# A change to a kernel

A Trainium2 kernel in Tile. Each change is traced through the code before it is run; then its result is given, and at the end why.

## The inputs

From the reference program:

~~~python
D_MODEL = 2048
BATCH = 1
SEQ = 256
DEPTH = 1
N_META = 16
SB_HEADS = 8
SB_HEAD_DIM = D_MODEL // 16
SB_WIDTH = SB_HEADS * SB_HEAD_DIM
POOL_WINDOWS = (2, 4, 8, 16)
POOL_GROUPS = len(POOL_WINDOWS)
POOL_WIDTH = D_MODEL // 2
POOL_GROUP_DIM = POOL_WIDTH // POOL_GROUPS
Q_BLOCK = 128
RMS_EPS = 1e-6
IN_SIZES = (SB_WIDTH, SB_WIDTH, SB_WIDTH, SB_WIDTH, POOL_WIDTH, POOL_WIDTH, D_MODEL, D_MODEL)
IN_COLS = sum(IN_SIZES)
CHUNK = 64
RET_HEADS = 8
RET_DK = D_MODEL // 16
RET_DV = D_MODEL // RET_HEADS
GDN_HEADS = 16
GDN_DK = D_MODEL // GDN_HEADS
GDN_DV = D_MODEL // GDN_HEADS
CONV_K = 4
XATTN_HEADS = 4
XATTN_DH = D_MODEL // XATTN_HEADS
MEM_TOKENS = 256
D_FF = 4 * D_MODEL
ROPE_THETA = 10000.0
NORM_EPS = 1e-6
GDN_QKV = 2 * GDN_HEADS * GDN_DK + GDN_HEADS * GDN_DV
IN_SPLITS = (RET_HEADS * RET_DK, RET_HEADS * RET_DK, RET_HEADS * RET_DV, RET_HEADS * RET_DV,
             GDN_QKV, GDN_HEADS, GDN_HEADS, GDN_HEADS * GDN_DV, D_MODEL, D_MODEL)
def setup_inputs(seed=0):
    out = dict(first_inputs(seed))
    for name, value in second_inputs(seed + 1).items():
        if name != "x":
            out[name + "_2"] = value
    return out
def setup_inputs(seed=0):
    import zlib
    import numpy as np
    out = dict(_drawn_inputs(seed))
    spreads = {}
    factors = {'norm_gain': 4.155,
     'norm_mix_g_2': 3.348,
     'ret_gn_g_2': 8.0,
     'gdn_norm_g_2': 8.0,
     'norm_x_g_2': 8.0,
     'norm_mem_g_2': 8.0,
     'norm_ffn_g_2': 13.912,
     'norm_final_g_2': 7.729}
    for name, (base, spread) in spreads.items():
        noise = np.random.default_rng([zlib.crc32(name.encode()), seed]).standard_normal(out[name].shape)
        drawn = base * np.exp(spread * noise) if base else spread * noise
        out[name] = jnp.asarray(drawn.astype(out[name].dtype))
    for name, factor in factors.items():
        out[name] = (out[name] * factor).astype(out[name].dtype)
    return out
~~~

## The kernel

This version passes the check below. Parts that the changes do not touch are left out, as marked.

~~~python
import math
from collections import defaultdict
from contextlib import ExitStack
import numpy as np
import concourse.bass as bass
import concourse.tile as tile
from concourse import mybir
F32 = mybir.dt.float32
F32R = mybir.dt.float32r
I32 = mybir.dt.int32
AF = mybir.ActivationFunctionType
ALU = mybir.AluOpType
# ... lines 13 to 15 left out
P = 128
D = 2048
KB = 16
SEQ = 256
META = 16
# ... lines 21 to 27 stand in the diff
        self.kind, self.w, self.c0, self.ncols, self.kblks = kind, w, c0, ncols, kblks
        self.act, self.evac, self.tokens = act, evac, tokens
        self.kper = CH // ncols
        self.nch = kblks // self.kper
        self.ps = None
        self.late = 0
class Kern:
    def __init__(self, tc, a, ctx, dbg=None):
        self.tc, self.nc, self.a, self.dbg = tc, tc.nc, a, dbg
        nc = tc.nc
        self.V, self.S, self.G, self.T, self.Q, self.QS = nc.vector, nc.scalar, nc.gpsimd, nc.tensor, nc.sync, nc.sync
        self.sb = ctx.enter_context(tc.tile_pool(name="sb", bufs=1))
        self.pm = ctx.enter_context(tc.tile_pool(name="pm", bufs=4, space=PSUM))
# ... lines 41 to 60 stand in the diff
        return self.sb.tile([P, n], F32, tag="tiny" if n <= 8 else "tinyL", bufs=48 if n <= 8 else 4, name=self.nm(s))
    def bank(self):
        return self.pside.tile([P, 512], F32, tag="side", name=self.nm("side"))
    def tt(self, out, x, y, op, eng=None):
        (eng or self.V).tensor_tensor(out=out, in0=x, in1=y, op=op)
    def mul(self, out, x, y, eng=None):
        self.tt(out, x, y, ALU.mult, eng)
    def add(self, out, x, y, eng=None):
        self.tt(out, x, y, ALU.add, eng)
    def stt(self, out, x, s, y, op0, op1):
        self.V.scalar_tensor_tensor(out=out, in0=x, scalar=s, in1=y, op0=op0, op1=op1)
    def ts(self, out, x, s1, s2, op0, op1=None):
        if op1 is None:
# ... lines 74 to 76 left out
    def act(self, out, x, f, scale=1.0, bias=0.0, accum=None):
        if accum is None:
            self.S.activation(out, x, f, bias=bias, scale=scale)
        else:
            self.S.activation(out, x, f, bias=bias, scale=scale, accum_out=accum)
    def mm(self, out, l, r, start=True, stop=True):
        self.T.matmul(out, l, r, start=start, stop=stop)
    def tr(self, out, x, n):
        self.T.transpose(out, x, self.ident[:n, :n])
    def powm(self, out, x, n, e=None):
        self.tt(out, x, self.mhalf[: x.shape[0], :n], ALU.pow, self.G)
    def dump(self, name, ap):
# ... lines 89 to 95 stand in the diff
        if overlap and len(groups) >= 2:
            g0, g1 = groups[:2]
            groups = groups[2:]
            e0 = (g0.nch * 3) // 4
            e1 = (g1.nch * 3) // 4
            for g, lo, hi in ((g0, 0, e0), (g1, 0, e1), (g0, e0, g0.nch), (g1, e1, g1.nch)):
                seq += [(g, i) for i in range(lo, hi)]
        for g in groups:
            seq += [(g, i) for i in range(g.nch)]
        return seq
    def load(self, ch):
        g, i = ch[:2]
        raw = self.sb.tile([P, CH], F32, tag="raw", bufs=N_RAW, name=self.nm("raw"))
        k0 = i * g.kper
        src = g.w[k0 * P : (k0 + g.kper) * P, g.c0 : g.c0 + g.ncols].rearrange("(k p) n -> p k n", p=P)
        self.Q.dma_start(raw.rearrange("p (k n) -> p k n", k=g.kper), src)
        return raw
    def upper(self, raw):
        hi = self.sb.tile([P, CH], F32R, tag="whi", bufs=N_HI, name=self.nm("whi"))
        self.S.copy(hi, raw)
        return raw, hi
    def lower(self, raw, hi):
        lo = self.sb.tile([P, CH], F32R, tag="wlo", bufs=N_LO, name=self.nm("wlo"))
        self.tt(lo, raw, hi.bitcast(F32), ALU.subtract)
        return hi, lo
    def product(self, g, i, hi, lo):
        n = g.ncols
        if g.ps is None:
            nb = 2 if g.kind == "S" else n // P
            g.ps = [self.pm.tile([P, 512], F32, tag="main", name=self.nm("main")) for _ in range(nb)]
        t0, t1 = g.tokens
        for part in range(2):
            for kk in range(g.kper):
                k = i * g.kper + kk
                xh, xl = g.act(k)
                first, last = part == 0 and k == 0, part == 1 and k == g.kblks - 1
                if g.kind == "S":
                    wh, wl = hi[:, kk * n : (kk + 1) * n], lo[:, kk * n : (kk + 1) * n]
                    for tb in range(2):
                        s = slice(t0 + tb * P, t0 + (tb + 1) * P)
                        if part == 0:
                            self.mm(g.ps[tb], xh[:, s], wh, first, False)
# ... lines 138 to 140 left out
                else:
                    for b in range(n // P):
                        s = slice(kk * n + b * P, kk * n + (b + 1) * P)
                        o = g.ps[b][:, : t1 - t0]
                        if part == 0:
                            self.mm(o, hi[:, s], xh[:, t0:t1], first, False)
                            self.mm(o, hi[:, s], xl[:, t0:t1], False, False)
                        else:
                            self.mm(o, lo[:, s], xh[:, t0:t1], False, last)
    def lane(self, gen, parity):
        self.lanes.append([gen, parity])
    def advance(self, which=None):
        for ln in list(self.lanes):
            if which is None or ln[1] == which or ln[1] == 2:
# ... lines 155 to 158 left out
    def run(self, seq):
        n = len(seq)
        raws, his, parts = {}, {}, {}
        seen = [0, 0, 0]
        def ahead(kind, j):
            while seen[kind] <= min(j, n - 1):
                c = seen[kind]
                seen[kind] += 1
                if kind == 0:
                    raws[c] = self.load(seq[c])
                elif kind == 1:
                    his[c] = self.upper(raws.pop(c))
                else:
                    parts[c] = self.lower(*his.pop(c))
# ... lines 173 to 179 left out
        for i in range(n):
# ... lines 181 to 185 left out
            if done is not None:
                done.evac(done.ps)
                done = None
            g, ch = seq[i]
            self.product(g, ch, *parts.pop(i))
            if ch == g.nch - 1:
                if g.late:
# ... lines 193 to 206 stand in the diff
        nc, V, G, a = self.nc, self.V, self.G, self.a
        self.S.preload_act_table_set("exp_and_others")
        self.ident = self.c("ident", [P, P])
# ... lines 210 to 228 left out
    def gains(self):
        a, Q = self.a, self.Q
# ... lines 231 to 233 left out
        Q.dma_start(st0, a["norm_gain"][0].rearrange("(k p) -> k p", p=P))
        ps = self.bank()
        self.tr(ps[:, :16], st0, 16)
        self.V.tensor_copy(self.gT0, ps[:, :16])
        def rest():
            r = 0
            for n, rows in (("norm_mix_g_2", 16), ("norm_x_g_2", 16), ("norm_mem_g_2", 16), ("norm_ffn_g_2", 16),
                            ("pool_scale", 8)):
                Q.dma_start(st[r : r + rows, :], a[n][0].rearrange("(k p) -> k p", p=P))
                self.gcol[n] = r
                r += rows
            yield
            yield
            ps = self.bank()
            self.tr(ps[:, :72], st, 72)
            self.V.tensor_copy(self.gT, ps[:, :72])
            self.ts(self.gT[:, 64:72], self.gT[:, 64:72], 0.5, None, ALU.mult)
        return rest
# ... lines 252 to 254 left out
    def conv_weights(self):
        a, Q = self.a, self.Q
# ... lines 257 to 259 left out
        for i in range(2):
            Q.dma_start(sts[i], rows[i * 96 : (i + 1) * 96, :])
        yield
        yield
        ps = self.bank()
# ... lines 265 to 267 left out
    def rope_tables(self):
        a, Q, V = self.a, self.Q, self.V
        pi_ = self.A("posi", dt=I32)
        Q.dma_start(pi_, a["positions_2"][0:1, :].to_broadcast([P, SEQ]))
        rc = self.c("ropec", [P, 2])
        Q.dma_start(rc, a["rope_const"])
        ang = self.B("ang", SEQ)
        n1 = self.B("n1", SEQ)
# ... lines 276 to 279 left out
        for span in (1024.0, 1.0):
            c = 2.0 * math.pi * span
            self.ts(n1, ang, 1.0 / c, magic, ALU.mult, ALU.add)
            self.ts(n1, n1, magic, None, ALU.subtract)
            rest = c
            for _ in range(3):
                m, e = math.frexp(rest)
                part = math.ldexp(round(m * 4096.0) / 4096.0, e)
                rest -= part
                self.stt(ang, n1, -part, ang, ALU.mult, ALU.add)
# ... lines 290 to 297 stand in the diff
        self.act(self.cosT, n1, AF.Sin)
        self.ts(self.sinT, self.sinT, rc[:, 1:2], None, ALU.mult)
        self.dump("cosT", self.cosT)
        self.dump("sinT", self.sinT)
    def rstd(self, out, ss, n, scale=1.0 / D, eps=1e-6, p=P):
        t = self.tiny("rs", n)
        self.ts(t[:p], ss, scale, eps, ALU.mult, ALU.add)
        self.powm(out, t[:p], n)
    def sumcols(self, out, parts, p=P):
        self.V.tensor_reduce(out=out, in_=parts, axis=AX.X, op=ALU.add)
    def bcast(self, out, cols):
        dgs = []
        for col, p in cols:
            dg = self.A("dg", P)
            self.ts(dg[:p, :p], self.ident[:p, :p], col, None, ALU.mult)
            dgs.append((dg, p))
# ... lines 314 to 318 left out
                o += p
            self.V.tensor_copy(out, ps[:, :o])
        self.at(1, product)
# ... lines 322 to 327 stand in the diff
            for tb in range(2):
                self.tr(ps[:, tb * P : (tb + 1) * P], nat[tb][:, j * P : (j + 1) * P], P)
            mk = self.W if wide else self.A
            hi, lo = mk("thi", dt=F32R), mk("tlo", dt=F32R)
            s = scale if gain is None else self.gain(gain, k0 + j)
            self.split_from(ps[:, :SEQ], s, hi, lo)
            store[k0 + j] = (hi, lo)
    def block1(self):
        a, Q, V, S, T = self.a, self.Q, self.V, self.S, self.T
        x, meta = a["x"][0], a["meta_tokens"]
        self.xn = [[None] * 4, [None] * 4]
        self.ss = self.c("ss", [P, 12])
        self.hT = {}
        metas = []
        self.metas = []
        for c in range(4):
# ... lines 344 to 350 stand in the diff
        for tb in range(2):
            self.Q.dma_start(self.xn[tb][c], x[tb * P : (tb + 1) * P, sl])
        self.Q.dma_start(self.metas[c], meta[:, sl])
    def block1_turn(self, c):
        for j in range(4):
            k = c * 4 + j
            ps = self.bank()
            for tb in range(2):
                self.tr(ps[:, META + tb * P : META + (tb + 1) * P], self.xn[tb][c][:, j * P : (j + 1) * P], P)
            self.tr(ps[:, :META], self.metas[c][:, j * P : (j + 1) * P], META)
            hi, lo = self.A("hhi", 272, F32R), self.A("hlo", 272, F32R)
            self.split_from(ps[:, :272], self.gain("norm_gain", k), hi, lo)
            self.hT[k] = (hi, lo)
    def norm1(self, c):
        self.V.memset(self.ss, 0.0) if c == 0 else None
        jk = self.B("junk")
        self.act(jk[:META], self.metas[c], AF.Square, accum=self.ss[:META, 8 + c : 9 + c])
        jk = self.B("junk")
        self.act(jk, self.xn[0][c], AF.Square, accum=self.ss[:, c : c + 1])
        jk = self.B("junk")
        self.V.tensor_tensor_reduce(out=jk, in0=self.xn[1][c], in1=self.xn[1][c], op0=ALU.mult, op1=ALU.add,
                                    scale=1.0, scalar=0.0, accum_out=self.ss[:, 4 + c : 5 + c])
# ... lines 373 to 378 left out
        self.at(1, self.norm1b)
# ... lines 380 to 384 left out
    def groups1(self):
# ... lines 386 to 391 left out
        def gate(store, tag):
# ... lines 393 to 417 left out
        def evv(b0):
            def evac(ps):
# ... lines 420 to 424 left out
                def later():
                    for b in range(2):
                        pb = self.bank()
                        self.tr(pb[:META, :P], ts_[b][:, :META], P)
                        for j in range(2):
                            self.tr(pb[:, (j + 1) * P : (j + 2) * P], ts_[b][:, META + j * P : META + (j + 1) * P], P)
                        vn = self.B("vN")
                        S = self.S
                        S.copy(vn[:META, :P], pb[:META, :P])
                        S.copy(vn[:, P : 3 * P], pb[:, P : 3 * P])
                        self.vN[b0 + b] = vn
# ... lines 436 to 483 left out
        self.act(th, t, AF.Tanh, scale=0.5)
# ... lines 485 to 488 left out
    def attention(self, heads):
        for h in heads:
# ... lines 491 to 544 left out
            hi, lo = hl[:, 0:256], hl[:, 256:512]
# ... lines 546 to 549 left out
    def pooling(self):
# ... lines 551 to 553 left out
        for j in range(8):
# ... lines 555 to 564 left out
            while w < 2 ** (g + 1):
                t = self.A("win", 272)
                lo = 2 * w - 1
                self.add(t[:, lo:272], cur[:, lo:272], cur[:, lo - w : 272 - w], self.G)
# ... lines 569 to 572 left out
            self.stt(t, cur[:, META:272], 1.0 / w, u[:, META:272], ALU.mult, ALU.subtract)
            pooled[j] = t
            yield
        while len(self.sgp) < 8 or len(self.oA) < 8:
            yield
        sgp = {}
        for j in range(8):
            self.silu2(sgp, j, self.sgp.pop(j))
            if j % 2:
                yield
        while len(sgp) < 8:
            yield
        for g in range(4):
            for d in range(2):
# ... lines 587 to 591 left out
                self.stt(o, ps[:, :256], self.gain("pool_scale", j), sgp.pop(j), ALU.mult, ALU.mult)
                hi, lo = self.A("ohi", dt=F32R), self.A("olo", dt=F32R)
                self.S.copy(hi, o)
                self.tt(lo, o, hi.bitcast(F32), ALU.subtract)
                self.oP[j] = (hi, lo)
                yield
    def groups_out1(self):
        gs = []
        self.y = [[None] * 4, [None] * 4]
        self.h2T = {}
        self.ssa = self.c("ssa", [P, 16])
        w = self.a["w_out"][0]
        for g in range(4):
            def evac(ps, g=g):
                fg = self.B("fg")
                self.QS.dma_start(fg, self.a["final_gain"][g * 512 : (g + 1) * 512].unsqueeze(0).to_broadcast([P, 512]))
                nat = []
                self.yd = getattr(self, "yd", None) or [self.dr.tile([P, D], F32, tag=f"yd{tb}", name=f"yd{tb}") for tb in range(2)]
# ... lines 610 to 627 stand in the diff
            gs.append(Group("S", w, g * 512, 512, 16, lambda k: self.mT[k], evac))
        return gs
    def norm12(self):
        s = self.tiny("s", 4)
        self.sumcols(s, self.ssa.rearrange("p (a b) -> p a b", b=4))
# ... lines 633 to 635 left out
        def second():
            t = self.tiny("t")
            self.mul(t, self.rx1, self.rx1)
            self.mul(t, t, s[:, 2:4])
            self.rstd(r2, t, 2)
        self.at(1, second)
        self.at(2, lambda: self.norm12b(r2))
    def norm12b(self, r2):
        self.r12 = self.c("r12", [P, 2])
# ... lines 645 to 651 stand in the diff
        gab = self.A("gab", p=32)
        self.mul(gab, ps[0][:32, :SEQ], self.rB2[:32])
        z, l, th = self.A("gz", p=32), self.A("gl", p=32), self.A("gth", p=32)
        self.ts(z, gab, self.dtb, None, ALU.add)
        self.act(th, gab, AF.Tanh, scale=0.5)
# ... lines 657 to 660 left out
        self.act(l, l, AF.Exp, scale=-1.0)
# ... lines 662 to 665 left out
        def part2():
# ... lines 667 to 674 left out
            self.at(1, part3)
        def part3():
# ... lines 677 to 689 left out
            self.tt(self.egl, b[:, 32:48], self.gN[:, 0, :], ALU.subtract)
            self.act(self.egl, self.egl, AF.Exp)
            gr = self.A("gr", p=16)
            self.S.copy(gr, b[:16, P : 3 * P])
            self.grd = self.dr.tile([16, SEQ], F32, tag="grd", name="grd")
            self.QS.dma_start(self.grd, gr)
            self.flags.add("g")
        self.at(1, part2)
    def conv_silu(self, ps, blk, dst, key):
# ... lines 699 to 703 left out
        def scale():
# ... lines 705 to 720 left out
    def gdn_m(self, batch):
        V, G = self.V, self.G
# ... lines 723 to 727 left out
        def one(hh):
# ... lines 729 to 737 left out
            def s1():
# ... lines 739 to 741 left out
                for tb, s in enumerate(halves):
                    jk = self.A("jk", P)
                    V.tensor_tensor_reduce(out=jk, in0=ps[:, s], in1=self.ident, op0=ALU.mult, op1=ALU.add,
                                           scale=1.0, scalar=0.0, accum_out=kss[:, tb : tb + 1])
# ... lines 746 to 779 left out
        mb = [self.B("mb", p=64) for _ in range(2)]
# ... lines 781 to 789 left out
        for j in range(31):
            tj = v3(t[j // 16])[:, j % 16, 0 : j + 1]
            for o in range(2):
# ... lines 793 to 798 left out
                self.mul(w, v3(mb[o])[:, i0:16, j : j + 1].to_broadcast([64, m, j + 1]),
# ... lines 800 to 803 left out
        for o in range(2):
            self.QS.dma_start(rows(td, o), t[o])
            for o2 in range(2):
                self.S.copy(v3(mb[o])[:, :, 16 * o2 : 16 * o2 + 16],
# ... lines 808 to 810 left out
        for o in range(2):
            self.QS.dma_start(rows(xd, o), mb[o])
        yield
        self.flags.add(f"inv{batch}")
    def gdn(self, heads):
        V, G, S = self.V, self.G, self.S
        for h in heads:
            batch, hh = h // 8, h % 8
            while f"inv{batch}" not in self.flags or h not in self.gq or h not in self.gv:
                yield
            td, xd = self.td[batch], self.xd[batch]
            u = slice(2 * hh, 2 * hh + 2)
            x, t = self.W("X"), self.A("T", P)
# ... lines 824 to 828 left out
            self.QS.dma_start(gb, self.grd[h : h + 1, :].to_broadcast([P, SEQ]))
            for c in range(4):
                s = slice(32 * c, 32 * (c + 1))
                self.QS.dma_start(x3[s, :, s], xd[u, c].rearrange("u i j -> i u j"))
                if c < 3:
                    o = slice(32 * (c % 2), 32 * (c % 2) + 32)
                    self.QS.dma_start(t3[s, :, o], td[u, c].rearrange("u i j -> i u j"))
            yield
            k, q, v, m = self.gk.pop(h), self.gq.pop(h), self.gv.pop(h), self.gm.pop(h)
            dt, qs = self.A("dt"), self.A("qsq")
            for tb in range(2):
                s = slice(tb * P, (tb + 1) * P)
                self.act(dt[:, s], gb[:, s], AF.Relu, scale=-1.0, bias=self.gN[:, tb, h : h + 1])
            self.act(dt, dt, AF.Exp, scale=-1.0)
            self.act(qs, q, AF.Square)
            d3 = dt.rearrange("p (a b) -> p a b", a=2)
# ... lines 845 to 850 stand in the diff
                self.mm(b2[0:32, 384 + 32 * tb : 416 + 32 * tb], m3[32:64, tb, 0:32], x3[32:64, tb, 32:64])
                self.mm(b2[64:96, 384 + 32 * tb : 416 + 32 * tb], m3[96:128, tb, 64:96], x3[96:128, tb, 96:128])
            for tb in range(2):
                s = slice(tb * P, (tb + 1) * P)
                self.tr(b2[:, s], v[:, s], P)
            self.tr(b2[:, 256:384], k[:, 0:P], P)
            for tb in range(2):
                s = slice(tb * P, (tb + 1) * P)
                self.mm(b1[:, s], k[:, s], q[:, s])
            for tb in range(2):
                s = slice(tb * P, (tb + 1) * P)
# ... lines 862 to 865 left out
            rv, kd, at = self.A("rv"), self.A("kd", P), self.A("at")
            for tb in range(2):
                s = slice(tb * P, (tb + 1) * P)
                self.act(rv[:, s], b2[:, s], AF.Copy, scale=self.ha[:, h, tb : tb + 1])
            self.act(kd, b2[:, 256:384], AF.Copy, scale=self.egl[:, h : h + 1])
            self.mul(at, b1[:, 0:256], dt)
# ... lines 872 to 876 left out
            for tb in range(2):
                s, o = slice(32 * tb, 32 * tb + 32), slice(32 * tb, 32 * tb + 32)
# ... lines 879 to 883 left out
            S.copy(t3[32:64, :, 0:32], pv[32:64])
# ... lines 885 to 928 left out
            jk = self.A("jk")
# ... lines 930 to 948 left out
    def rope(self, ps, store, key):
        t, rot = self.A("rt"), self.A("rot")
        self.mul(t, ps[:, :SEQ], self.rB2)
# ... lines 952 to 954 left out
        def turn():
            self.mul(rot, rot, self.sinT, self.G)
            self.mul(t, t, self.cosT)
        def finish():
            self.add(t, t, rot)
            self.at(1, lambda: store.__setitem__(key, t))
        self.at(2, swap)
        self.at(5, turn)
        self.at(7, finish)
    def retention(self):
        V = self.V
        for h in range(8):
            while h not in self.rq or h not in self.rk or (0, h // 2) not in self.rv:
# ... lines 968 to 970 left out
            q, k = self.rq.pop(h), self.rk.pop(h)
# ... lines 972 to 976 left out
            self.mul(s[:, 0:256], b[:, 0:256], dt)
            self.mul(s[:, 256:384], b[:, 256:384], dt[:, 0:P])
            yield
            b = self.bank()
            c = slice((h % 2) * 256, (h % 2) * 256 + 256)
            rv0, rv1 = self.rv[(0, h // 2)], self.rv[(1, h // 2)]
# ... lines 983 to 987 left out
                V.bn_stats(out=st[:, tb * 6 : tb * 6 + 6], in_=b[:, tb * 256 : tb * 256 + 256])
                V.bn_aggr(out=mv[:, 2 * tb : 2 * tb + 2], in_=st[:, tb * 6 : tb * 6 + 6])
            self.rstd(rs, mv[:, 1:4:2], 2, 1.0, 1e-5)
# ... lines 991 to 998 stand in the diff
            yield
    def groups2(self):
        a = self.a
        w = a["w_in_2"][0]
        hact = lambda k: self.h2T[k]
        self.gk, self.gq, self.gv, self.gm = {}, {}, {}, {}
        self.rq, self.rk, self.rv = {}, {}, {}
        self.td, self.xd = {}, {}
        self.yg = [[None] * 4, [None] * 4]
        self.yr = [[None] * 4, [None] * 4]
# ... lines 1009 to 1013 left out
        def conv(store, base, h0):
            def evac(ps):
                for b in range(2):
                    self.conv_silu(ps[b], base // P + h0 + b, store, h0 + b)
            return evac
# ... lines 1019 to 1025 stand in the diff
        for batch in range(2):
            if batch:
                for g in range(4):
                    gs.append(Group("S", w, 2048 + g * 512, 512, 16, hact, evv(g)))
            for j in range(4):
                h = batch * 8 + 2 * j
                gs.append(Group("W", w, qkv + 2048 + h * P, 256, 16, hact, conv(self.gk, 2048, h)))
                if h == 2:
                    gs.append(Group("W", w, 12288, P, 16, hact, self.gdn_gates))
            for j in range(4):
                h = batch * 8 + 2 * j
                gs.append(Group("W", w, qkv + h * P, 256, 16, hact, conv(self.gq, 0, h)))
                gs.append(Group("W", w, qkv + 4096 + h * P, 256, 16, hact, conv(self.gv, 4096, h)))
        def evr(store, h0):
            def evac(ps):
                for b in range(2):
                    self.rope(ps[b], store, h0 + b)
            return evac
        for j in range(4):
            gs.append(Group("W", w, j * 256, 256, 16, hact, evr(self.rq, 2 * j)))
            gs.append(Group("W", w, 1024 + j * 256, 256, 16, hact, evr(self.rk, 2 * j)))
        self.m2T = {}
        for g in range(4):
            c = g * 512
            def evs(ps, g=g, y=None, n=None, gn=False):
                assert getattr(self, n) >= (2 if n == "yrn" else 4) * (g + 1), (n, g, self.step)
# ... lines 1052 to 1055 left out
                for tb in range(2):
                    self.act(ths[tb], ps[tb], AF.Tanh, scale=self.hr12[:, tb : tb + 1])
                def rest():
                    for tb in range(2):
                        th, yt = ths[tb], y[tb][g]
                        self.stt(th, th, 1.0, ps[tb], ALU.add, ALU.mult)
                        self.stt(yt, th, self.hr12[:, tb : tb + 1], yt, ALU.mult, ALU.mult)
                def rest2():
                    for tb in range(2):
                        self.mul(y[tb][g], y[tb][g], gnb)
                self.at(1, rest)
                if gn:
                    self.at(3, rest2)
            def evg(ps, g=g, y=None, last=False):
                ths = [self.B("th") for _ in range(2)]
                for tb in range(2):
                    self.act(ths[tb], ps[tb], AF.Tanh, scale=self.hr12[:, tb : tb + 1])
                def rest():
                    for tb in range(2):
                        yt, yr = y[tb][g], self.yr[tb][g]
                        self.stt(yt, ths[tb], 1.0, yt, ALU.add, ALU.mult)
                        if last:
                            self.add(yr, yr, yt)
                self.at(0, rest)
                if last:
                    nat = [self.yr[tb][g] for tb in range(2)]
                    self.at(1, lambda: self.transposed(nat, g * 4, self.m2T, None, 0.5, False))
            import functools as ft
            gs.append(Group("S", w, 4096 + c, 512, 16, hact, ft.partial(evs, y=self.yr, n="yrn", gn=True)))
            gs.append(Group("S", w, 14368 + c, 512, 16, hact, ft.partial(evg, y=self.yr)))
# ... lines 1086 to 1091 stand in the diff
        r = self.c(rname, [P, 4])
# ... lines 1093 to 1101 stand in the diff
                    else:
                        self.add(y, ps[tb], y)
                nat = [self.y[tb][g] for tb in range(2)]
                self.at(1, lambda: self.transposed(nat, g * 4, store, gain, wide=first))
                def sq():
                    for tb in range(2):
                        jk = self.B("junk")
                        self.act(jk, nat[tb], AF.Square, accum=ssp[:, tb * 4 + g : tb * 4 + g + 1])
# ... lines 1110 to 1114 left out
                self.at(1, sq)
            gs.append(Group("S", w, g * 512, 512, 16, act, evac))
        return gs, r
    def memory(self):
        a = self.a
        self.memT = {}
        ssm = self.c("ssm", [P, 8])
        self.rm = self.c("rm", [P, 2])
        for c in range(4):
            nat = []
            for tb in range(2):
                t = self.B("mem")
                self.Q.dma_start(t, a["mem_2"][0, tb * P : (tb + 1) * P, c * 512 : (c + 1) * 512])
# ... lines 1128 to 1134 stand in the diff
        s = self.tiny("s")
        self.sumcols(s, ssm.rearrange("p (a b) -> p a b", b=4))
        self.rstd(self.rm, s, 2)
        self.rBm = self.A("rBm")
        yield
        self.bcast(self.rBm, [(self.rm[:, 0:1], P), (self.rm[:, 1:2], P)])
    def groups_x(self):
        a = self.a
        mact = lambda k: self.memT[k]
        self.KT, self.xq, self.Vm, self.oX = {}, {}, {}, {}
        wkv, wq = a["w_xkv_2"][0], a["w_xq_2"][0]
        gk, gq, gv = [], [], []
# ... lines 1147 to 1168 stand in the diff
        V, S = self.V, self.S
        sc = None
        for h in range(4):
            while 4 * h + 3 not in self.xq or 4 * h + 3 not in self.KT or "r3" not in self.flags:
                yield
            if sc is None:
                sc = self.c("xsc", [P, 4])
                self.ts(sc[:, 0:2], self.r3[:, 0:2], 512 ** -0.5, None, ALU.mult)
                self.ts(sc[:, 2:4], self.r3[:, 0:2], -(512 ** -0.5), None, ALU.mult)
# ... lines 1178 to 1185 stand in the diff
                self.xq.pop(4 * h + d), self.KT.pop(4 * h + d)
            mx, sm, rc = self.tiny("mx"), self.tiny("sm"), self.tiny("rc")
            self.V.tensor_reduce(out=mx, in_=b.rearrange("p (a b) -> p a b", a=2), axis=AX.X, op=ALU.max)
            self.mul(mx, mx, sc[:, 2:4])
            p = self.B("p")
            for tb in range(2):
                s = slice(tb * 256, tb * 256 + 256)
                self.act(p[:, s], b[:, s], AF.Exp, scale=sc[:, tb : tb + 1], bias=mx[:, tb : tb + 1], accum=sm[:, tb : tb + 1])
            V.reciprocal(out=rc, in_=sm)
            for tb in range(2):
                s = slice(tb * 256, tb * 256 + 256)
                self.ts(p[:, s], p[:, s], rc[:, tb : tb + 1], None, ALU.mult)
            yield
            b = self.bank()
# ... lines 1200 to 1220 stand in the diff
                self.oX[4 * h + d] = (hi, lo)
                if d % 2:
                    yield
    def groups_ff(self):
# ... lines 1225 to 1230 left out
        for sl in range(4):
            acts = {}
            g1, g2 = [], []
            for j in range(8):
                def ev1(ps, j=j, acts=acts):
                    for b in range(2):
                        rl, v = self.A("rl"), self.A("rv")
                        hi, lo = self.W("fhi", dt=F32R), self.W("flo", dt=F32R)
                        self.act(rl, ps[b][:, :SEQ], AF.Relu)
                        def sq(b=b, rl=rl, v=v, hi=hi):
                            self.stt(v, ps[b][:, :SEQ], 0.0, rl, ALU.max, ALU.mult)
                            self.act(hi, rl, AF.Square)
                        def low(b=b, v=v, hi=hi, lo=lo):
                            self.tt(lo, v, hi.bitcast(F32), ALU.subtract)
                            acts[2 * j + b] = (hi, lo)
                        self.at(0, sq)
                        self.at(1, low)
                g1.append(Group("W", w1, sl * D + j * 256, 256, 16, lambda k: self.h4T[k], ev1))
            for g in range(4):
                def ev2(ps, g=g, sl=sl):
                    if sl == 0 and g == 0:
                        self.mul(rr, self.r4[:, 0:2], self.r4[:, 0:2])
                    if sl == 3:
                        fg = self.B("fg")
                        self.QS.dma_start(fg, a["norm_final_g_2"][g * 512 : (g + 1) * 512].unsqueeze(0).to_broadcast([P, 512]))
                    for tb in range(2):
                        y = self.y[tb][g]
                        self.stt(y, ps[tb], rr[:, tb : tb + 1], y, ALU.mult, ALU.add)
                        if sl == 3:
# ... lines 1260 to 1269 stand in the diff
                        self.rstd(r5, s, 2)
                        for gg in range(4):
                            for tb in range(2):
# ... lines 1273 to 1275 left out
                                else:
                                    self.act(y, y, AF.Copy, scale=r5[:, 0:1])
                                self.Q.dma_start(out[tb * P : (tb + 1) * P, gg * 512 : (gg + 1) * 512], y)
                g2.append(Group("S", w2[sl * D : (sl + 1) * D], g * 512, 512, 16, lambda k, acts=acts: acts[k], ev2))
            seqs += self.order(g1, sl == 0) + self.order(g2, True)
        return seqs
    def small_inputs(self):
        a, Q, V = self.a, self.Q, self.V
# ... lines 1284 to 1290 left out
        Q.dma_start(self.dtb[:16], a["gdn_dt_bias_2"][0].unsqueeze(1))
        Q.dma_start(self.alog[:16], a["gdn_a_log_2"][0].unsqueeze(1))
        self.gnB = self.c("gnB", [P, P])
        Q.dma_start(self.gnB, a["gdn_norm_g_2"][0:1, :].to_broadcast([P, P]))
        yield
        yield from self.rope_tables()
    def main(self):
# ... lines 1298 to 1300 left out
        g1 = self.groups1()
        g1[0].late = 4
        for c in range(4):
# ... lines 1304 to 1315 stand in the diff
        seq += self.order(g, True)
        seq += self.groups_ff()
        def later(gen, step):
            while self.step < step:
                yield
            yield from gen
        self.lane(self.small_inputs(), 2)
        self.lane(self.attention(range(0, 8, 2)), 0)
        self.lane(self.attention(range(1, 8, 2)), 1)
        self.lane(self.pooling(), 2)
        self.lane(self.gdn_m(0), 2)
        self.lane(self.gdn_m(1), 2)
# ... lines 1328 to 1337 stand in the diff
        Kern(tc, a, ctx, dbg).main()
_INS = ["x", "meta_tokens", "norm_gain", "w_in", "pool_w", "pool_scale", "w_attn_up", "w_pool_up", "w_out", "final_gain",
        "mem_2", "positions_2", "norm_mix_g_2", "w_in_2", "conv_w_2", "gdn_a_log_2", "gdn_dt_bias_2", "ret_gn_g_2",
        "gdn_norm_g_2", "w_out_2", "norm_x_g_2", "norm_mem_g_2", "w_xq_2", "w_xkv_2", "w_xo_2", "norm_ffn_g_2", "w_ff1_2",
# ... lines 1342 to 1346 left out
    same = (m // 64) == (n // 64)
# ... lines 1348 to 1352 left out
def kernel(**inputs):
# ... lines 1354 to 1362 left out
    aps["out"] = nc.dram_tensor("out_y", (1, SEQ, D), F32, kind="ExternalOutput").ap()
# ... lines 1364 to 1367 left out
~~~

## The check

Each version is built for the chip and then run in the instruction-level simulator with its race detector on. The run must end, and the outputs must be finite and agree with the reference within bounds. A version can fail by a data race, a semaphore race, a deadlock, NaN or inf, wrong values, a read of memory that it has not written, or a refusal by the build. The simulator fills memory that was never written with NaN and refuses most reads of bytes that still belong to an earlier tile. Tile gives a tile its slot at its first write; tiles of one tag take their slots in the order in which the code first writes them, while other ready work may be reordered; a deadlock over slots is found when the kernel is built.

## Change 1, to the kernel above

~~~diff
--- before.py
+++ after.py
@@ -21,7 +21,8 @@
 CH = 1024
 N_RAW, N_HI, N_LO = 4, 4, 3
 PF, AHEAD = 6, 2
-N_W, N_A, N_H, N_B = 40, 54, 18, 26
+N_W, N_H, N_Y = 40, 18, 8
+FLEX = ((48, 17), (54, 14), (76, 5))
 NEG = -1.0e30
 class Group:
     def __init__(self, kind, w, c0, ncols, kblks, act, evac, tokens=(0, SEQ)):
@@ -41,20 +42,32 @@
         self.pside = ctx.enter_context(tc.tile_pool(name="pside", bufs=4, space=PSUM))
         self.dr = ctx.enter_context(tc.tile_pool(name="dr", bufs=1, space=DRAM))
         self.uid = 0
+        self.phase(0)
         self.step = 0
         self.todo = defaultdict(list)
         self.lanes = []
         self.flags = set()
+        self.turn = self.called = -1
     def nm(self, s):
         self.uid += 1
         return f"{s}_{self.uid}"
     def A(self, s, n=SEQ, dt=F32, p=P):
-        tag, bufs = ("W", N_W) if n > SEQ else ("A", N_A) if n > P else ("H", N_H)
-        return self.sb.tile([p, n], dt, tag=tag, bufs=bufs, name=self.nm(s))
+        if n > SEQ or n <= P:
+            tag, bufs = ("W", N_W) if n > SEQ else ("H", N_H)
+            return self.sb.tile([p, n], dt, tag=tag, bufs=bufs, name=self.nm(s))
+        return self.flex.tile([p, n], dt, tag="A", bufs=self.fx[0], name=self.nm(s))
     def W(self, s, n=SEQ, dt=F32):
         return self.sb.tile([P, n], dt, tag="W", bufs=N_W, name=self.nm(s))
     def B(self, s, n=512, dt=F32, p=P):
-        return self.sb.tile([p, n], dt, tag="B", bufs=N_B, name=self.nm(s))
+        return self.flex.tile([p, n], dt, tag="B", bufs=self.fx[1], name=self.nm(s))
+    def Y(self, s):
+        return self.sb.tile([P, 512], F32, tag="Y", bufs=N_Y, name=self.nm(s))
+    def phase(self, i):
+        if i:
+            self.flexes.close()
+        self.fx = FLEX[i]
+        self.flexes = ExitStack()
+        self.flex = self.flexes.enter_context(self.tc.tile_pool(name=f"flex{i}", bufs=1))
     def c(self, s, shape, dt=F32):
         return self.sb.tile(shape, dt, tag=s, bufs=1, name=self.nm(s))
     def tiny(self, s, n=2):
@@ -89,7 +102,13 @@
         if self.dbg is not None and name in self.dbg:
             self.Q.dma_start(self.dbg[name], ap)
     def at(self, delay, fn):
-        self.todo[self.step + delay].append(fn)
+        self.todo[max(self.step + delay, self.called + 1)].append(fn)
+    def call(self):
+        fns = self.todo[self.step]
+        while fns:
+            fns.pop(0)()
+        del self.todo[self.step]
+        self.called = self.step
     def order(self, groups, overlap):
         seq = []
         groups = list(groups)
@@ -193,14 +212,12 @@
                     self.at(g.late, lambda g=g: g.evac(g.ps))
                 else:
                     done = g
-            for fn in self.todo.pop(self.step, []):
-                fn()
+            self.call()
             self.advance(i % 2)
             self.step += 1
         done.evac(done.ps)
         while self.todo or self.lanes:
-            for fn in self.todo.pop(self.step, []):
-                fn()
+            self.call()
             self.advance()
             self.step += 1
     def constants(self):
@@ -290,8 +307,8 @@
             self.stt(ang, n1, -rest, ang, ALU.mult, ALU.add)
             yield
         self.ts(ang, ang, -math.pi, math.pi, ALU.max, ALU.min)
-        self.cosT = self.A("cosT")
-        self.sinT = self.A("sinT")
+        self.cosT = self.c("cosT", [P, SEQ])
+        self.sinT = self.c("sinT", [P, SEQ])
         self.act(self.sinT, ang, AF.Sin)
         self.act(n1, ang, AF.Abs)
         self.ts(n1, n1, -1.0, math.pi / 2, ALU.mult, ALU.add)
@@ -322,6 +339,16 @@
     def split_from(self, src, scale, hi, lo):
         self.act(hi, src, AF.Copy, scale=scale)
         self.stt(lo, src, scale, hi.bitcast(F32), ALU.mult, ALU.subtract)
+    def parts(self, x, hi, lo, store, key):
+        self.S.copy(hi, x)
+        def rest():
+            self.tt(lo, x, hi.bitcast(F32), ALU.subtract)
+            self.at(1, lambda: store.__setitem__(key, (hi, lo)))
+        self.at(0, rest)
+    def mm3(self, out, l, r, start, stop):
+        self.mm(out, l[0], r[0], start, False)
+        self.mm(out, l[0], r[1], False, False)
+        self.mm(out, l[1], r[0], False, stop)
     def transposed(self, nat, k0, store, gain, scale=None, wide=True):
         for j in range(4):
             ps = self.bank()
@@ -344,7 +371,7 @@
             m = self.B("xm", p=META)
             self.metas.append(m)
             for tb in range(2):
-                self.xn[tb][c] = self.B("x")
+                self.xn[tb][c] = self.Y("x")
     def block1_load(self, c):
         x, meta = self.a["x"][0], self.a["meta_tokens"]
         sl = slice(c * 512, (c + 1) * 512)
@@ -610,18 +637,20 @@
                 for tb in range(2):
                     x1 = self.xn[tb][g]
                     self.add(x1, ps[tb], x1)
-                    y = self.B("y")
-                    self.mul(y, x1, fg)
-                    self.y[tb][g] = y
-                    nat.append(y)
-                self.at(1, lambda: self.transposed(nat, g * 4, self.h2T, "norm_mix_g_2"))
+                    jk = self.B("junk")
+                    self.act(jk, x1, AF.Square, accum=self.ssa[:, tb * 4 + g : tb * 4 + g + 1])
+                def gained():
+                    for tb in range(2):
+                        y = self.y[tb][g] = self.B("y")
+                        self.mul(y, self.xn[tb][g], fg)
+                        nat.append(y)
                 def sq():
                     for tb in range(2):
                         jk = self.B("junk")
-                        self.act(jk, self.xn[tb][g], AF.Square, accum=self.ssa[:, tb * 4 + g : tb * 4 + g + 1])
-                        jk = self.B("junk")
                         self.act(jk, self.y[tb][g], AF.Square, accum=self.ssa[:, 8 + tb * 4 + g : 9 + tb * 4 + g])
                         self.QS.dma_start(self.yd[tb][:, g * 512 : (g + 1) * 512], self.y[tb][g])
+                self.at(0, gained)
+                self.at(1, lambda: self.transposed(nat, g * 4, self.h2T, "norm_mix_g_2"))
                 self.at(1, sq)
                 if g == 3:
                     self.at(2, self.norm12)
@@ -645,7 +674,7 @@
         self.mul(self.r12, self.rx1, r2)
         self.hr12 = self.c("hr12", [P, 2])
         self.ts(self.hr12, self.r12, 0.5, None, ALU.mult)
-        self.rB2 = self.A("rB2")
+        self.rB2 = self.c("rB2", [P, SEQ])
         self.bcast(self.rB2, [(self.r12[:, 0:1], P), (self.r12[:, 1:2], P)])
     def gdn_gates(self, ps):
         V, a = self.V, self.a
@@ -845,6 +874,9 @@
             G.affine_select(out=d3, in_=d3, pattern=[[0, 2], [1, P]], compare_op=ALU.is_ge, fill=0.0, base=0,
                             channel_multiplier=-1)
             yield
+            while self.turn == self.step:
+                yield
+            self.turn = self.step
             b1, b2 = self.bank(), self.bank()
             m3 = m.rearrange("p (a b) -> p a b", a=2)
             for tb in range(2):
@@ -991,8 +1023,7 @@
             yield
             g = h // 2
             for tb in range(2):
-                if self.yr[tb][g] is None:
-                    self.yr[tb][g] = self.B("yr")
+                self.yr[tb][g] = self.rv[(tb, g)]
                 self.ts(self.yr[tb][g][:, c], b[:, tb * 256 : tb * 256 + 256], mv[:, 2 * tb : 2 * tb + 1], rs[:, tb : tb + 1],
                         ALU.subtract, ALU.mult)
             self.yrn += 1
@@ -1019,7 +1050,7 @@
         def evv(g):
             def evac(ps):
                 for tb in range(2):
-                    t = self.B("rv")
+                    t = self.Y("rv")
                     self.act(t, ps[tb], AF.Copy, scale=self.r12[:, tb : tb + 1])
                     self.rv[(tb, g)] = t
             return evac
@@ -1086,6 +1117,12 @@
             gs.append(Group("S", w, 12320 + c, 512, 16, hact, ft.partial(evs, y=self.yg, n="ygn")))
             gs.append(Group("S", w, 16416 + c, 512, 16, hact, ft.partial(evg, y=self.yg, last=True)))
         return gs
+    def reload(self, g=0):
+        for tb in range(2):
+            self.y[tb][g] = self.Y("y")
+            self.Q.dma_start(self.y[tb][g], self.yd[tb][:, g * 512 : (g + 1) * 512])
+        if g < 3:
+            self.at(3, lambda: self.reload(g + 1))
     def residual_groups(self, w, act, first, store, gain, rname):
         gs = []
         ssp = self.c(rname + "ss", [P, 8])
@@ -1093,9 +1130,6 @@
         for g in range(4):
             def evac(ps, g=g):
                 for tb in range(2):
-                    if first:
-                        self.y[tb][g] = self.B("y")
-                        self.Q.dma_start(self.y[tb][g], self.yd[tb][:, g * 512 : (g + 1) * 512])
                     y = self.y[tb][g]
                     if first:
                         self.stt(y, y, self.rx1[:, tb : tb + 1], ps[tb], ALU.mult, ALU.add)
@@ -1128,7 +1162,7 @@
                 nat.append(t)
             for _ in range(4):
                 yield
-            self.transposed(nat, c * 4, self.memT, "norm_mem_g_2", wide=False)
+            self.transposed(nat, c * 4, self.memT, "norm_mem_g_2", wide=0)
             for tb in range(2):
                 jk = self.B("junk")
                 self.act(jk, nat[tb], AF.Square, accum=ssm[:, tb * 4 + c : tb * 4 + c + 1])
@@ -1147,22 +1181,23 @@
         for j in range(8):
             def evk(ps, j=j):
                 for b in range(2):
-                    t = self.W("KT")
+                    t = self.A("KT")
+                    hi, lo = self.W("Khi", dt=F32R), self.W("Klo", dt=F32R)
                     self.mul(t, ps[b][:, :SEQ], self.rBm)
-                    self.KT[2 * j + b] = t
+                    self.parts(t, hi, lo, self.KT, 2 * j + b)
             gk.append(Group("W", wkv, j * 256, 256, 16, mact, evk))
             def evq(ps, j=j):
                 for b in range(2):
-                    t = self.A("xq")
-                    self.S.copy(t, ps[b][:, :SEQ])
-                    self.xq[2 * j + b] = t
+                    hi, lo = self.A("xqh", dt=F32R), self.A("xql", dt=F32R)
+                    self.parts(ps[b][:, :SEQ], hi, lo, self.xq, 2 * j + b)
             gq.append(Group("W", wq, j * 256, 256, 16, lambda k: self.h3T[k], evq))
         for g in range(4):
             def evv(ps, g=g):
                 for tb in range(2):
-                    t = self.B("Vm")
-                    self.act(t, ps[tb], AF.Copy, scale=self.rm[:, tb : tb + 1])
-                    self.Vm[(tb, g)] = t
+                    for e in range(2):
+                        hi, lo = self.A("Vh", dt=F32R), self.A("Vl", dt=F32R)
+                        self.split_from(ps[tb][:, e * 256 : e * 256 + 256], self.rm[:, tb : tb + 1], hi, lo)
+                        self.Vm[(tb, g, e)] = (hi, lo)
             gv.append(Group("S", wkv, D + g * 512, 512, 16, mact, evv))
         return gk, gq, gv
     def cross(self):
@@ -1178,8 +1213,8 @@
             b = self.bank()
             for tb in range(2):
                 for d in range(4):
-                    self.mm(b[:, tb * 256 : tb * 256 + 256], self.xq[4 * h + d][:, tb * P : (tb + 1) * P], self.KT[4 * h + d],
-                            d == 0, d == 3)
+                    q = [t[:, tb * P : (tb + 1) * P] for t in self.xq[4 * h + d]]
+                    self.mm3(b[:, tb * 256 : tb * 256 + 256], q, self.KT[4 * h + d], d == 0, d == 3)
                 if tb == 0:
                     yield
             for d in range(4):
@@ -1200,21 +1235,20 @@
             for mb in range(2):
                 for tb in range(2):
                     self.tr(b[:, mb * 256 + tb * P : mb * 256 + (tb + 1) * P], p[:, tb * 256 + mb * P : tb * 256 + (mb + 1) * P], P)
-            pT = self.B("pT")
-            S.copy(pT, b)
-            self.pT[h] = pT
+            for mb in range(2):
+                self.parts(b[:, mb * 256 : mb * 256 + 256], self.W("pTh", dt=F32R), self.W("pTl", dt=F32R), self.pT, (mb, h))
             yield
     def cross_out(self):
         for h in range(4):
-            while h not in self.pT or (1, h) not in self.Vm:
+            while (1, h) not in self.pT or (1, h, 1) not in self.Vm:
                 yield
-            pT = self.pT.pop(h)
-            v0, v1 = self.Vm.pop((0, h)), self.Vm.pop((1, h))
+            yield
+            pT = [self.pT.pop((mb, h)) for mb in range(2)]
             for d in range(4):
                 b = self.bank()
-                s = slice(d * P, (d + 1) * P)
-                self.mm(b[:, 0:256], v0[:, s], pT[:, 0:256], True, False)
-                self.mm(b[:, 0:256], v1[:, s], pT[:, 256:512], False, True)
+                for mb in range(2):
+                    v = [t[:, (d % 2) * P : (d % 2 + 1) * P] for t in self.Vm[(mb, h, d // 2)]]
+                    self.mm3(b[:, 0:256], v, pT[mb], mb == 0, mb == 1)
                 hi, lo = self.W("xhi", dt=F32R), self.W("xlo", dt=F32R)
                 self.S.copy(hi, b[:, :256])
                 self.tt(lo, b[:, :256], hi.bitcast(F32), ALU.subtract)
@@ -1260,10 +1294,15 @@
                             jk = self.B("junk")
                             self.act(jk, y, AF.Square, accum=ssf[:, tb * 4 + g : tb * 4 + g + 1])
                     if sl == 3:
-                        for tb in range(2):
-                            z = self.B("z")
-                            self.mul(z, self.y[tb][g], fg)
-                            self.y[tb][g] = z
+                        def gained():
+                            for tb in range(2):
+                                z = self.B("z") if g == 3 else self.y[tb][g]
+                                self.mul(z, self.y[tb][g], fg)
+                                self.y[tb][g] = z
+                        if g < 3:
+                            self.at(1, gained)
+                        else:
+                            gained()
                     if sl == 3 and g == 3:
                         s, r5 = self.tiny("s"), self.tiny("r5")
                         self.sumcols(s, ssf.rearrange("p (a b) -> p a b", b=4))
@@ -1304,12 +1343,15 @@
             self.todo[2 + c // 2].append(lambda c=c: self.norm1(c))
         seq = self.order(g1, False)
         seq += self.order(self.groups_out1(), True)
+        self.todo[len(seq) + 5].append(lambda: self.phase(1))
         seq += self.order(self.groups2(), True)
+        self.todo[len(seq) - 1].append(self.reload)
         self.h3T, self.h4T = {}, {}
         self.pT = {}
         g, self.r3 = self.residual_groups(self.a["w_out_2"][0], lambda k: self.m2T[k], True, self.h3T, "norm_x_g_2", "r3")
         mark = len(seq)
         seq += self.order(g, True)
+        self.todo[len(seq) + 4].append(lambda: self.phase(2))
         gk, gq, gv = self.groups_x()
         seq += self.order(gq, True) + self.order(gk, False) + self.order(gv, False)
         g, self.r4 = self.residual_groups(self.a["w_xo_2"][0], lambda k: self.oX[k], False, self.h4T, "norm_ffn_g_2", "r4")
@@ -1328,10 +1370,11 @@
         for j in range(4):
             self.lane(self.gdn(range(j, 16, 4)), j % 2)
         self.lane(self.retention(), 0)
-        self.lane(later(self.memory(), mark + 34), 2)
+        self.lane(later(self.memory(), mark + 37), 2)
         self.lane(self.cross(), 0)
         self.lane(self.cross_out(), 1)
         self.run(seq)
+        self.flexes.close()
 def build(tc, a, dbg=None):
     with ExitStack() as ctx:
         ctx.enter_context(tc.manual_schedule())
~~~

### Trace

1. Inventory, in diff order.
- Constants: tags A and B leave `sb` for `flex` pools sized (48,17), (54,14), (76,5). Tag Y gets 8 slots of 2 KiB.
- `A`, `B`, `Y`, `phase`: pool routing. `at` and `call`: the callback queue.
- `cosT`, `sinT`, `rB2` become constants. `parts` and `mm3` are new helpers.
- `xn` moves to Y. `groups_out1` splits its evacuation. `gdn` gains a turn gate.
- `yr` aliases `rv`, which is in Y. `reload` fetches `yd` ahead of the residual.
- KT, xq, Vm and pT become F32R pairs. ff multiplies by `fg` in place for g<3. Phases switch at two steps, and memory starts at mark+37.

2. Space. The old A+B is 54+52 = 106 KiB. The new shared part is Y 16 plus three 1 KiB constants, 19 KiB. Phase 0 is 48+34 = 82, phase 1 is 54+28 = 82, phase 2 is 76+10 = 86. The largest total is 105 KiB, below the passing 106.

3. Can `call` lose or strand a callback? In `run`, evac happens before `call`, when `called` is step-1, so `at(0)` lands in the current step. Inside `call` the list is popped live, so an `at(0)` from a callback still runs. From a lane, `called` equals step, so max gives step+1. `del` removes the entry that the defaultdict made, so the final loop can end.

4. Phase 1 switch. With L the length after `groups_out1`, the last evac is at L. `gained` runs at L, transposed and sq at L+1, norm12 at L+2, second at L+3, norm12b at L+4. The switch is at L+5. The bcast product also at L+5 reads `dg`, which is `A("dg", P)`, n<=P, so tag H in `sb`. `rB2` is a constant. h2T uses W. The first groups2 evac: if the first two groups are W of 256 columns (nch 4, e=3), g0 ends at L+6 and evacuates at L+7, in phase 1. Lines 1019 to 1025 are only partly visible, but the printed loop starts with that group for batch 0.

5. Phase 2 switch. Residual groups have kper 2 and nch 8, so four give 32 chunks. The last product reading m2T (A in flex1, `wide` False) is at mark+31. The last evac is mark+32, its sq and transposed mark+33. The switch is at mark+36. Memory used to start at mark+34 and would have crossed it; it now starts at mark+37, so memT and `rBm` are born in flex2. h3T is wide, so W, untouched by the switch.

6. Tag Y. xn 8 tiles: the last read is `gained` at L for g=3. rv then takes 8. Is rv overwritten before it is read? Head h's products read columns c of rv0 and rv1 before the yield, then `self.ts(self.yr[tb][g][:, c]...)` writes the same columns. Head h+1 uses the other half. Sound.

7. `reload`, with M = mark. Calls at M-1, M+2, M+5, M+8. The yr pairs for g 0..2 were transposed at least 30 steps before the end. The g=3 pair is read at M+1 by transposed and is needed only at M+8. All 8 slots suffice. Residual g0 (6 chunks, then g1's 6, then 2) ends at M+13, evac M+14, after reload(0). g=3 is loaded at M+8 and used at M+32. `yd` was written around L. Tile orders that DRAM tile.

8. Memory lane timing. Loads at 37, transposed at 41, 45, 49, 53 relative to mark. gq takes 8×4 chunks from 32 to 63; gk product begins at 64, its evac at 68 and needs `rBm`, issued at 55. Names exist in time. B there: two mem tiles plus junk, with cross's `p` later; 5 slots hold.

9. Tag A in phase 2: memT 32, xq 32, rBm 1, KT temporaries 2, in all 67 of 76. Vm adds 8 per gv group, first at mark+104. Cross on parity 0 handles head 0 at about 74 to 78, and head 3 scores by about 100, so xq is free before Vm grows: 32+1+32. h4T's 32 follow after memT ends. That fits.

10. Tag W (40): h3T's 32 end at mark+63; KT pairs start at 68, 8 per head, at most about 16 live. pT adds 4 per head, 16 in all. During cross_out, pT falling from 16 while oX grows by 8 gives at most 24+4+8 = 36. That also fits.

11. oX before use? With E = mark+128, Vm for head 3 arrives at E. cross_out yields once, then writes d0,d1 and d2,d3 by about E+5. Product k=12 is g0 chunk 6, at E+12. Ready. pT pairs: `(1, h)` is stored after `(0, h)` in the same step, so both pops succeed.

12. Deferred PSUM reads. xq's `rest` reads ps after product(i) may claim two main banks. Those are the banks of the group before, evacuated four steps earlier; in the overlap g1 evacuates at index 8 while g2 takes g0's banks. No cycle. For pT, the side bank is held one more step; that is one of four slots.

13. Operands. `mm3` gives start only on the first product and stop on the last, both F32R. V slices: block e = d//2, columns (d%2)*128, which equals the old d*P. Scores use tokens tb*P. A second start in the same bank clears bits only, per the Trainium skill's PSUM page, and the tb 0 sums are complete by then.

14. ff in place: `jk` squares y before `gained` multiplies it; g=3 uses z and calls directly because no later step is due before the output. g=2's callback runs about seven steps earlier. Values are the same.

15. Turn gate: two lanes of one parity cannot issue this section in one step. A blocked lane returns two steps later. It delays heads slightly; the assertion on `ygn` has a margin set in part by left-out lines. No printed line breaks it.

16. Tags A 48 and B 17 in phase 0: xn's 8 left B (26-8 = 18, now 17), and y is short lived. For A, 54 becomes 48 with cosT and sinT gone. The full live set is in left-out lines; junk and y are staggered by `gained`. This is open, not shown to fail.

17. Weighing. No printed line gives a fault. The leftover risk is a slot deadlock in phase 0 or 1, then the `ygn` assertion. The riskiest new access is the Y reload over yr's slots, closed by `self.at(3, lambda: self.reload(g + 1))`, which puts g=3 at M+8 after the transpose at M+1. The forecast is that it passes.

Verdict before the run: it passes the check (chance of passing: 73 in 100).

### Result

The version passed the check.

## Why change 1 passed

A near version deadlocked:

~~~text
DeadlockException: Deadlock detected!
Tile junk_5479_28929 (needed by I-28930, InstActivation from kernel.py::94) is waiting for a slot of tag 'B' of pool 'flex2' (bufs=5); all of that tag's slots are held by fg_5478_28926, z_5439_28728, z_5440_28730, z_5450_28776, z_5451_28778.
Tile raw_5488_28970 (needed by I-28971, InstDMACopy from kernel.py::130) is waiting for a slot of tag 'raw' of pool 'sb' (bufs=4); all of that tag's slots are held by raw_5469_28884, raw_5472_28902, raw_5475_28920, raw_5485_28952.
If the tiles on a line above must be live at the same time, raise bufs= for their tag or give some of them another tag.
  line 1402, in kernel: with tile.TileContext(nc) as tc:
~~~

From that version to this one:

~~~diff
--- before.py
+++ after.py
@@ -1295,8 +1295,13 @@
                             self.act(jk, y, AF.Square, accum=ssf[:, tb * 4 + g : tb * 4 + g + 1])
                     if sl == 3:
-                        for tb in range(2):
-                            z = self.B("z")
-                            self.mul(z, self.y[tb][g], fg)
-                            self.y[tb][g] = z
+                        def gained():
+                            for tb in range(2):
+                                z = self.B("z") if g == 3 else self.y[tb][g]
+                                self.mul(z, self.y[tb][g], fg)
+                                self.y[tb][g] = z
+                        if g < 3:
+                            self.at(1, gained)
+                        else:
+                            gained()
                     if sl == 3 and g == 3:
                         s, r5 = self.tiny("s"), self.tiny("r5")
~~~

The narrow place is tag `B` in the last phase, where `FLEX` gives 5 slots. The scaled rows must wait for `r5`, computed only in the `sl == 3 and g == 3` evacuation. The near version took `self.B("z")` for every `g`. Two `z` from g=0, two from g=1 and g=2's `fg` fill all 5, so g=2's `junk`, the output of the Square on ScalarE, never gets a slot. The message lists exactly one `fg` and four `z`. No `z` can be released before g=3, which lies behind that Square. The stalled `raw` is likely a consequence, because `self.S.copy(hi, raw)` runs on the same engine.

Here `z = self.B("z") if g == 3 else self.y[tb][g]` multiplies g=0 to 2 in place in the tiles of tag `Y`, so nothing of theirs stays in `B`. At g=3 the need is one `fg`, two `junk` and two `z`, at most 5, and the `junk` tiles end once their Squares are done. The one-step delay of `gained` holds `fg` one step longer, and g=2's callback still runs seven steps before g=3's evacuation. The rule comes from the message: simultaneously live tiles of a tag must fit its `bufs`.

On a chip. No chip run of this version is shown, and a pass in the simulator leaves that open.

The trace in hindsight. The forecast was right, but the deciding count is missing. Step 14 reaches the right lines and checks only order and values, never the `B` slots: one `fg`, two `junk`, two `z` against 5. Step 8 counts `B` only for the memory lane and cross's `p`. Step 17 is false in "The leftover risk is a slot deadlock in phase 0 or 1": phase 2 has a `B` count too, at most 5 of 5, and the near version deadlocked there. Step 4 is false in saying that lines 1019 to 1025 are only partly visible: the diff prints all seven, the old `evv`; what stays hidden before the group loop is lines 1009 to 1013. Its chosen riskiest access, the `reload`, is sound but was not this case's narrow place. The other counts, recomputed, hold. Steps 15 and 16 left the `ygn` assertion and phase 0 slots open on left-out lines; the pass settles both for the build.

To carry over. When a change cuts the `bufs` of a tag, count for each phase every tile of that tag that must wait for a late value, such as a final norm, and add the temporaries of the evacuation that produces it.
